# A change to a kernel

A Trainium2 kernel in Tile. Each change is traced through the code before it is run; then its result is given, and at the end why.

## The inputs

From the reference program:

~~~python
D_MODEL = 1024
BATCH = 1
SEQ = 2048
DEPTH = 1
ATTN_HEADS = 8
KV_HEADS = 2
Q_PER_KV = ATTN_HEADS // KV_HEADS
HEAD_DIM = 64
D_ATTN = ATTN_HEADS * HEAD_DIM
D_KV = KV_HEADS * HEAD_DIM
WINDOW = 128
BLOCK = 128
NUM_BUCKETS = 32
MAX_DISTANCE = 128
D_SSM = 512
SSM_GROUP = 16
N_SSM_GROUPS = D_SSM // SSM_GROUP
SSM_STATE = 64
N_DIRS = 2
N_BRANCHES = 2
EPS = 1e-6
NEG_INF = -1e30
D_IN = D_ATTN + 2 * D_KV + D_ATTN + 2 * D_SSM + N_BRANCHES * D_MODEL
SPLITS = (D_ATTN,
          D_ATTN + D_KV,
          D_ATTN + 2 * D_KV,
          2 * D_ATTN + 2 * D_KV,
          2 * D_ATTN + 2 * D_KV + D_SSM,
          2 * D_ATTN + 2 * D_KV + 2 * D_SSM)
kernel_name = "hybrid_gated_swa_s5_block"
_drawn_inputs = setup_inputs
def setup_inputs(seed: int = 0) -> dict:
    key = jax.random.key(seed)
    ks = jax.random.split(key, 24)
    nrm = lambda k, shape, scale: jax.random.normal(k, shape, jnp.float32) * scale
    L, G, P, C = DEPTH, N_SSM_GROUPS, SSM_STATE, SSM_GROUP
    a_im_init = math.pi * jnp.arange(P, dtype=jnp.float32)
    return {
        "x": nrm(ks[0], (BATCH, SEQ, D_MODEL), 1.0),
        "norm_gain": 1.0 + nrm(ks[1], (L, D_MODEL), 0.02),
        "w_in": nrm(ks[2], (L, D_MODEL, D_IN), D_MODEL ** -0.5),
        "b_gate": nrm(ks[3], (L, N_BRANCHES * D_MODEL), 0.02),
        "attn_sink": nrm(ks[4], (L, ATTN_HEADS), 0.5),
        "rel_bias_table": nrm(ks[5], (NUM_BUCKETS, ATTN_HEADS), 0.5),
        "ssm_a_re": -0.5 + nrm(ks[6], (L, N_DIRS, G, P), 0.01),
        "ssm_a_im": a_im_init + nrm(ks[7], (L, N_DIRS, G, P), 0.01),
        "ssm_log_dt": jax.random.uniform(ks[8], (L, N_DIRS, G), jnp.float32,
                                         math.log(1e-3), math.log(1e-1)),
        "ssm_b_re": nrm(ks[9], (L, N_DIRS, G, P, C), (2 * C) ** -0.5),
        "ssm_b_im": nrm(ks[10], (L, N_DIRS, G, P, C), (2 * C) ** -0.5),
        "ssm_c_re": nrm(ks[11], (L, N_DIRS, G, C, P), (2 * P) ** -0.5),
        "ssm_c_im": nrm(ks[12], (L, N_DIRS, G, C, P), (2 * P) ** -0.5),
        "ssm_d": nrm(ks[13], (L, D_SSM), 1.0),
        "w_glu": nrm(ks[14], (L, D_SSM, D_SSM), D_SSM ** -0.5),
        "b_glu": nrm(ks[15], (L, D_SSM), 0.02),
        "w_branch_attn": nrm(ks[16], (L, D_ATTN, D_MODEL), D_ATTN ** -0.5),
        "w_branch_ssm": nrm(ks[17], (L, D_SSM, D_MODEL), D_SSM ** -0.5),
        "w_out": nrm(ks[18], (L, D_MODEL, D_MODEL), D_MODEL ** -0.5),
        "final_norm_gain": 1.0 + nrm(ks[19], (D_MODEL,), 0.02),
    }
def setup_inputs(seed=0):
    import zlib
    import numpy as np
    out = dict(_drawn_inputs(seed))
    spreads = {}
    factors = {'norm_gain': 8.0,
     'b_gate': 21.74,
     'attn_sink': 8.0,
     'rel_bias_table': 3.25,
     'ssm_a_re': 64.0,
     'ssm_a_im': 46.2,
     'ssm_log_dt': 46.528,
     'ssm_b_re': 64.0,
     'ssm_b_im': 64.0,
     'ssm_c_re': 64.0,
     'ssm_c_im': 63.936,
     'b_glu': 40.097,
     'final_norm_gain': 8.044}
    for name, (base, spread) in spreads.items():
        noise = np.random.default_rng([zlib.crc32(name.encode()), seed]).standard_normal(out[name].shape)
        drawn = base * np.exp(spread * noise) if base else spread * noise
        out[name] = __import__('jax').numpy.asarray(drawn.astype(out[name].dtype))
    for name, factor in factors.items():
        out[name] = (out[name] * factor).astype(out[name].dtype)
    return out
~~~

## The kernel

This version passes the check below. Parts that the changes do not touch are left out, as marked.

~~~python
from contextlib import ExitStack
import concourse.bass as bass
import concourse.tile as tile
from concourse import mybir
from concourse._compat import with_exitstack
F32 = mybir.dt.float32
F32R = mybir.dt.float32r
I32 = mybir.dt.int32
BF16 = mybir.dt.bfloat16
AF = mybir.ActivationFunctionType
ALU = mybir.AluOpType
AX = mybir.AxisListType
PSUM = bass.MemoryType.PSUM
DRAM = bass.MemoryType.DRAM
S = 2048
D = 1024
KD = 8
BLK = 512
NBLK = 4
COL_Q, COL_K, COL_V, COL_ZA, COL_U, COL_ZS, COL_G = 0, 512, 640, 768, 1280, 1792, 2304
G, P, C, T = 32, 64, 16, 8
M = S // T
GB = 4
RATE1 = 1.336
RATEP = 2.2
RATE2 = 1.237
RATE3 = 1.499
WLAG = 2
WOP = 1
GELU_Q = 0.044715 ** 0.5
LAG = 3
# ... lines 32 to 41 left out
):
    nc = tc.nc
    V, A, Q, PE = nc.vector, nc.scalar, nc.gpsimd, nc.tensor
# ... lines 45 to 47 left out
    dram = ctx.enter_context(tc.tile_pool(name="dram", bufs=1, space=DRAM))
    def scratch(name, shape):
        if dbg and name in dbg:
            return dbg[name]
        return dram.tile(shape, F32, name=name)
# ... lines 53 to 62 left out
    bS = scratch("bS", [8, 512])
    zS = scratch("zS", [G // GB, 128, 15 * C])
    hS = scratch("hS", [2, 128, KD, BLK])
    const = ctx.enter_context(tc.tile_pool(name="const", bufs=1))
    wp = ctx.enter_context(tc.tile_pool(name="wp", bufs=1))
    h_pool = ctx.enter_context(ExitStack())
    stg = h_pool.enter_context(tc.tile_pool(name="stg", bufs=4))
    ps = ctx.enter_context(tc.tile_pool(name="ps", bufs=1, space=PSUM))
    PSB = {"pj": 3, "s1": 2, "s2": 2, "s3": 1}
    def bank(tag):
        return ps.tile([128, 512], F32, tag=tag, name=tag, bufs=PSB[tag])
    stores = []
    def store(dst, src):
        stores.append((1, dst, src))
    def flush(all_=False):
        keep = []
        for n, d, s in stores:
            if n <= 0 or all_:
                A.dma_start(out=d, in_=s)
            else:
                keep.append((n - 1, d, s))
        stores[:] = keep
    HALF = "half"
    sides = []
    laters = []
    def later(n, f):
        laters.append((n, f))
    def tick():
        flush()
        due = [f for n, f in laters if n <= 1]
        laters[:] = [(n - 1, f) for n, f in laters if n > 1]
        for f in due:
            f()
        turn()
    def turn():
        for sd in sides:
            if sd["done"]:
                continue
            sd["credit"] += 0.5 * sd["rate"]
            while sd["credit"] > 0.0:
                try:
                    sd["credit"] -= 0.5 if next(sd["gen"]) is HALF else 1.0
                except StopIteration:
                    sd["done"] = True
                    break
    def add_side(gen, rate=1.0):
        sd = {"gen": gen, "rate": rate, "credit": 0.0, "done": False}
        sides.append(sd)
        return sd
    def tick_side(sd):
        next(sd["gen"], None)
    def drain(sd):
        while not sd["done"]:
            tick()
    wraw = {}
    def load_w(key, src, kt, cols, tag="raw", bufs=2):
        r = wp.tile([128, KD, 128], F32, tag=tag, name="raw", bufs=bufs)
        v = r.rearrange("p k c -> p (k c)")[:, 0:kt * cols].rearrange("p (k c) -> p k c", k=kt)
        nc.sync.dma_start(out=v, in_=src.rearrange("(k p) c -> p k c", p=128))
        wraw[key] = v
    def low_part(eng, lo, r, hi):
        n = lo.shape[1]
        step = max(1, n // 4) if eng is Q else n
        for k in range(0, n, step):
            ks = slice(k, k + step)
            eng.tensor_tensor(lo[:, ks], r[:, ks], hi[:, ks].bitcast(F32), ALU.subtract)
    def split_w(key, kt, cols, tag="w", bufs=3, eng=Q):
        r = wraw.pop(key)
        res = []
        for nm in ("h", "l"):
            t = wp.tile([128, KD, 128], F32R, tag=tag + nm, name=tag + nm, bufs=bufs)
            res.append(t.rearrange("p k c -> p (k c)")[:, 0:kt * cols].rearrange("p (k c) -> p k c", k=kt))
        A.activation(res[0], r, AF.Copy)
        low_part(eng, res[1], r, res[0])
        return res
# ... lines 138 to 140 left out
    def wload_to(i):
        while wpos["load"] <= min(i, len(witems) - 1):
            r = wp.tile([128, KD, 128], F32, tag="raw", name="raw", bufs=2)
# ... lines 144 to 171 left out
    def wnext(ahead=1):
        wahead(1 + ahead)
        return wsplit.pop(0)
    def wahead(n):
        while len(wsplit) < n and wpos["split"] < len(witems):
            wsplit_next()
    def wpre():
        wload_to(1)
        wsplit_next()
    def mm3(pt, w, r, kt, start=True, stop=True):
        for k in range(kt):
            PE.matmul(pt, w[0][:, k], r[0][:, k], start=start and k == 0, stop=False)
            PE.matmul(pt, w[0][:, k], r[1][:, k], start=False, stop=False)
            PE.matmul(pt, w[1][:, k], r[0][:, k], start=False, stop=stop and k == kt - 1)
            if k == 3 and kt == KD:
                tick()
            elif k % 4 == 1:
                turn()
    ident = const.tile([128, 128], F32, name="ident")
    A.dma_start(out=ident, in_=c_ident)
    mhalf = const.tile([128, 4], F32, name="mhalf")
    V.memset(mhalf, -0.5)
    ngain = const.tile([128, KD], F32, name="ngain")
    A.dma_start(out=ngain, in_=norm_gain[0].rearrange("(k p) -> p k", p=128))
    hp = h_pool.enter_context(tc.tile_pool(name="hp", bufs=2))
    hblk = {}
    xt = {}
    def load_x(pool, b, tiles=range(4)):
        for i in tiles:
            t = pool.tile([128, D], F32, tag="x", name="x", bufs=8)
            nc.sync.dma_start(out=t, in_=x[b * BLK + i * 128:b * BLK + (i + 1) * 128, :])
            xt[b, i] = t
    def square(pool, b, i, ss):
        junk = pool.tile([128, D], BF16, tag="junk", name="junk", bufs=1)
        A.activation(junk, xt[b, i], AF.Square, accum_out=ss[:, i:i + 1])
    def stat(ss, rs, sl):
        V.tensor_scalar(rs[:, sl], ss[:, sl], 1.0 / D, 1e-6, ALU.mult, ALU.add)
        Q.tensor_tensor(rs[:, sl], rs[:, sl], mhalf[:, sl], ALU.pow)
    def make_h(pool, b):
        ss = pool.tile([128, 4], F32, tag="ss", name="ss", bufs=2)
        rs = pool.tile([128, 4], F32, tag="rs", name="rs", bufs=2)
# ... lines 213 to 219 left out
        for _ in range(3):
            yield
        hh = hp.tile([128, KD, BLK], F32R, tag="hh", name="hh")
        hl = hp.tile([128, KD, BLK], F32R, tag="hl", name="hl")
# ... lines 224 to 233 left out
    bg2 = const.tile([128, 16], F32, name="bg2")
    def load_bg2():
        A.dma_start(out=bg2, in_=b_gate[0].rearrange("(k p) -> p k", p=128))
        Q.tensor_scalar(bg2, bg2, 0.5, 1.0, ALU.mult, ALU.mult)
    def proj(kind, e, b, w):
        pt = bank("pj")
        mm3(pt, w, hblk[b], KD)
        evac(kind, e, b, pt)
    def start(pool, keys, wsplit, wt):
        ss = pool.tile([128, 4], F32, tag="ss", name="ss", bufs=2)
        rs = pool.tile([128, 4], F32, tag="rs", name="rs", bufs=2)
        def sq(i):
            square(pool, 0, i, ss)
            stat(ss, rs, slice(i, i + 1))
        def scale(i):
            V.tensor_scalar_mul(xt[0, i], xt[0, i], rs[:, i:i + 1])
# ... lines 250 to 254 left out
        hh = hp.tile([128, KD, BLK], F32R, tag="hh", name="hh")
        hl = hp.tile([128, KD, BLK], F32R, tag="hl", name="hl")
        hblk[0] = (hh, hl)
        pts = [bank("pj") for _ in keys]
        HB = BLK // 2
        def hk(k, c):
            pt = bank(("s1", "s2")[k % 2])[:, 0:HB]
            for i in range(2):
                PE.transpose(pt[:, i * 128:(i + 1) * 128], xt[0, c * 2 + i][:, k * 128:(k + 1) * 128], ident)
            cs = slice(c * HB, (c + 1) * HB)
            A.activation(hh[:, k, cs], pt, AF.Copy, scale=ngain[:, k:k + 1])
            V.scalar_tensor_tensor(hl[:, k, cs], pt, ngain[:, k:k + 1], hh[:, k, cs].bitcast(F32), ALU.mult, ALU.subtract)
        def mm(i, c, k, wi, hi):
            cs = slice(c * HB, (c + 1) * HB)
            PE.matmul(
                pts[i][:, cs], wt[keys[i]][wi][:, k], hblk[0][hi][:, k, cs], start=k == 0 and wi == 0 and hi == 0,
                stop=k == KD - 1 and wi == 1,
            )
# ... lines 273 to 311 left out
    def evac(kind, e, b, pt):
        tok = slice(b * BLK, (b + 1) * BLK)
        st = stg.tile([128, BLK], F32, tag="st", name="st")
# ... lines 315 to 322 left out
        elif kind == "v":
            A.activation(st, pt, AF.Copy)
            def flip():
                p2 = bank("s2")
                for i in range(4):
                    PE.transpose(p2[:, i * 128:(i + 1) * 128], st[:, i * 128:(i + 1) * 128], ident)
                s2 = stg.tile([128, BLK], F32, tag="st", name="st")
                A.activation(s2, p2, AF.Copy)
                store(vS[tok, :].rearrange("(a p) c -> p a c", p=128), s2.rearrange("p (a c) -> p a c", a=4))
# ... lines 332 to 335 left out
        elif kind in ("za", "zs"):
            th = stg.tile([128, BLK], F32, tag="th", name="th", bufs=2)
            A.activation(th, pt, AF.Tanh, scale=0.5)
            V.scalar_tensor_tensor(st, th, 1.0, pt, ALU.add, ALU.mult)
            store((zaS if kind == "za" else zsS)[row, tok], st)
        else:
            A.activation(st, pt, AF.Tanh, scale=0.5, bias=bg2[:, e:e + 1])
            store(gS[row, tok], st)
        tick()
    BASE = {"q": COL_Q, "k": COL_K, "v": COL_V, "za": COL_ZA, "u": COL_U, "zs": COL_ZS, "g": COL_G}
    def wcols(kind, e):
        c0 = BASE[kind] + e * 128
        return w_in[:, c0:c0 + 128]
    prm_pool = ctx.enter_context(ExitStack())
    prm = prm_pool.enter_context(tc.tile_pool(name="prm", bufs=1))
    wi_re = prm.tile([128, G, T], F32, name="wi_re")
    wi_im = prm.tile([128, G, T], F32, name="wi_im")
    wo_re = prm.tile([128, G, T], F32, name="wo_re")
    wo_im = prm.tile([128, G, T], F32, name="wo_im")
    rho = prm.tile([128, G], F32, name="rho")
    el_re = prm.tile([128, G, 16], F32, name="el_re")
    el_im = prm.tile([128, G, 16], F32, name="el_im")
    eh_re = prm.tile([128, G, 8], F32, name="eh_re")
    eh_im = prm.tile([128, G, 8], F32, name="eh_im")
    bx_re = prm.tile([128, G + 1, C], F32, name="bx_re")
    bx_im = prm.tile([128, G + 1, C], F32, name="bx_im")
    bb_re, bb_im = bx_re[:, 0:G], bx_im[:, 0:G]
    cc_re = prm.tile([128, G, C], F32, name="cc_re")
    cc_im = prm.tile([128, G, C], F32, name="cc_im")
    dd = prm.tile([128, G // GB], F32, name="dd")
    eye = prm.tile([128, C], F32, name="eye")
    class Later:
        def __init__(self):
            self.ops = []
        def __getattr__(self, name):
            return lambda *a, **k: self.ops.append(lambda: getattr(nc.vector, name)(*a, **k))
    def ssm_params(pool):
        n_ = [0]
        def sm(shape=(128, G), dt=F32):
            n_[0] += 1
            return pool.tile(list(shape), dt, name=f"sm{n_[0]}")
# ... lines 377 to 387 left out
        craw = {}
        for i, src in enumerate((ssm_c_re, ssm_c_im)):
            craw[i] = sm((128, 4, 128))
            for d in range(2):
# ... lines 392 to 397 left out
        for t in (bx_re, bx_im):
            Q.memset(t[:, G:], 0.0)
        for g in range(GB):
            nc.sync.dma_start(out=dd[g * 32:g * 32 + C], in_=ssm_d[0].rearrange("(i g c) -> g c i", g=GB, c=C)[g])
        yield 0.5
        pt = bank("s2")
# ... lines 404 to 408 left out
        nc.vector.tensor_copy(ld, pt[:, 64:96])
        for i, dst in enumerate((cc_re, cc_im)):
            pt = bank("s2")
            for a in range(4):
# ... lines 413 to 415 left out
        V = Later()
        def tt(o, a, b, op):
            V.tensor_tensor(o, a, b, op)
            return o
        def ts(o, a, s1, s2, o1, o2):
            if s2 is None:
                V.tensor_scalar(o, a, s1, None, o1)
            else:
                V.tensor_scalar(o, a, s1, s2, o1, o2)
            return o
        def stt(o, a, s, b, o1, o2):
            V.scalar_tensor_tensor(o, a, s, b, o1, o2)
            return o
        MAGIC = 12582912.0
        def rnd(a, mul):
            o = ts(sm(), a, mul, MAGIC, ALU.mult, ALU.add)
            return ts(o, o, MAGIC, None, ALU.subtract, None)
        def horner(z, cs):
            o = ts(sm(), z, cs[0], cs[1], ALU.mult, ALU.add)
            for c_ in cs[2:]:
                tt(o, o, z, ALU.mult)
                ts(o, o, c_, None, ALU.add, None)
            return o
# ... lines 439 to 501 left out
        def cmul(or_, oi_, a, b):
            tt(t1, a[0], b[0], ALU.mult)
            tt(t2, a[1], b[1], ALU.mult)
            t3 = n3
            t4 = n4
            tt(t3, a[0], b[1], ALU.mult)
            tt(t4, a[1], b[0], ALU.mult)
            tt(or_, t1, t2, ALU.subtract)
            tt(oi_, t3, t4, ALU.add)
# ... lines 511 to 520 left out
        tb = [pool.tile([128, G, C], F32, tag=f"tb{i}", name=f"tb{i}") for i in range(4)]
# ... lines 522 to 526 left out
        tt(tb[3], bb_im, crb, ALU.mult)
        tt(bb_re, tb[0], tb[1], ALU.subtract)
        tt(bb_im, tb[2], tb[3], ALU.add)
        e8 = ts(sm(), xr, 8.0, None, ALU.mult, None)
# ... lines 531 to 537 left out
        for _ in range(2):
            cmul(cs, sn, w, w)
        lo = lambda i: (el_re[:, :, i], el_im[:, :, i])
        hi = lambda i: (eh_re[:, :, i], eh_im[:, :, i])
        cmul(*lo(1), w, w)
        def powers(re, im, n):
            m = 2
            while m < n:
                a = (re[:, :, m // 2], im[:, :, m // 2])
                cmul(re[:, :, m], im[:, :, m], a, a)
                k = m - 1
                x_ = [t[:, :, 1:m] for t in (re, im)]
                y_ = [t[:, :, m:m + 1].to_broadcast([128, G, k]) for t in (re, im)]
                t_ = [t[:, :, 0:k] for t in tb]
                tt(t_[0], x_[0], y_[0], ALU.mult)
                tt(t_[1], x_[1], y_[1], ALU.mult)
                tt(t_[2], x_[0], y_[1], ALU.mult)
                tt(t_[3], x_[1], y_[0], ALU.mult)
                tt(re[:, :, m + 1:2 * m], t_[0], t_[1], ALU.subtract)
                tt(im[:, :, m + 1:2 * m], t_[2], t_[3], ALU.add)
                m *= 2
        def unit(re, im, n):
            a, b = tb[0][:, :, 0:n], tb[1][:, :, 0:n]
            tt(a, re, re, ALU.mult)
            tt(b, im, im, ALU.mult)
            tt(a, a, b, ALU.add)
            ts(a, a, -0.5, 1.5, ALU.mult, ALU.add)
            tt(re, re, a, ALU.mult)
            tt(im, im, a, ALU.mult)
# ... lines 567 to 571 left out
        unit(eh_re, eh_im, 8)
        for n, op in enumerate(V.ops):
            op()
            if n % 6 == 5:
                yield
    def ssm(pool):
        f, b_ = slice(0, 64), slice(64, 128)
        st = {}
        raw_u = {}
        NB = G // GB
        sh = [128, GB, T, C]
        def bc(t, i, wide):
            return t[:, i * GB:(i + 1) * GB].unsqueeze(3 if wide else 2).to_broadcast(sh)
        def product(o, p, q, eng):
            for n, (a, b, c, d, op) in enumerate(
                ((p[0], q[0], p[1], q[1], ALU.subtract), (p[0], q[1], p[1], q[0], ALU.add))
            ):
                for g in range(0, o[n].shape[1], 2 if eng is Q else GB):
                    if eng is Q:
                        gs = slice(g, g + 2)
                        tmp = [pool.tile([128, 2, T, C], F32, tag=f"t{m}", name=f"t{m}") for m in range(2)]
                    else:
                        gs = slice(0, GB)
                        r = rtile().rearrange("p g r m -> p g (r m)")
                        tmp = [r[:, m].rearrange("p (g j c) -> p g j c", g=GB, c=C) for m in range(2)]
                    eng.tensor_tensor(tmp[0], a[:, gs], b[:, gs], ALU.mult)
                    eng.tensor_tensor(tmp[1], c[:, gs], d[:, gs], ALU.mult)
                    eng.tensor_tensor(o[n][:, gs], tmp[0], tmp[1], op)
        def rtile():
            return pool.tile([128, 2, 2, M], F32, tag="rt", name="rt")
        def table(o, i, p_re, p_im, q_re, q_im, eng):
            pr, pi, qr, qi = bc(p_re, i, 1), bc(p_im, i, 1), bc(q_re, i, 0), bc(q_im, i, 0)
            product(o, (pr, pi), (qr, qi), eng)
        def prep_w(i, eng=Q):
            o = [pool.tile(sh, F32, tag=f"wt{n}", name=f"wt{n}") for n in range(2)]
            st[i] = {"wt": o}
            table(o, i, wi_re, wi_im, bb_re, bb_im, eng)
        def prep_o(i, eng=Q):
            raw_o[i] = [pool.tile(sh, F32, tag=f"wo{n}", name=f"wo{n}") for n in range(2)]
            table(raw_o[i], i, wo_re, wo_im, cc_re, cc_im, eng)
        def prep_e(i, half):
            e = [pool.tile([128, 2, M], F32, tag=t, name=t, bufs=2) for t in ("ec", "es")]
            g = slice(i * GB + half * 2, i * GB + half * 2 + 2)
            fs = [128, 2, 8, 16]
            p = [t[:, g].unsqueeze(3).to_broadcast(fs) for t in (eh_re, eh_im)]
            q = [t[:, g].unsqueeze(2).to_broadcast(fs) for t in (el_re, el_im)]
            product([t[:, :, 127:255].rearrange("p g (a b) -> p g a b", b=16) for t in e], p, q, Q)
            ph[i, half] = e
        def mirror_e(i, half):
            for n, t in enumerate(ph[i, half]):
                A.activation(t[:, :, 126::-1], t[:, :, 128:255], AF.Copy, scale=1.0 - 2.0 * n)
        def parts(hi, lo, raw):
            A.activation(hi, raw, AF.Copy)
            V.tensor_tensor(lo, raw, hi.bitcast(F32), ALU.subtract)
            return hi, lo
        def split_o(i):
            st[i]["ws"] = [
                parts(*(pool.tile(sh, F32R, tag=f"ws{n}{t}", name=f"ws{n}{t}") for t in "hl"), r)
                for n, r in enumerate(raw_o.pop(i))
            ]
        def sign_o(i):
            wo = raw_o[i]
            A.activation(wo[1], wo[1], AF.Copy, scale=-1.0)
            ncc = pool.tile([128, GB, C], F32, tag="ncc", name="ncc")
            A.activation(ncc, cc_im[:, i * GB:(i + 1) * GB], AF.Copy, scale=-1.0)
            st[i]["ncc"] = ncc
        def chan(t, g):
            return bass.AP(tensor=t.tensor, offset=t.offset + g * C * T * M, ap=[[M, T], [T * M, C], [1, M]])
        def load_u(i, half):
            lo = pool.tile([128, 2, M], F32R, tag=f"U{half}l", name=f"U{half}l", bufs=2)
            raw = lo.bitcast(F32)
            for j in range(2):
                A.dma_start(out=raw[:, j], in_=chan(uS, i * GB + half * 2 + j))
            raw_u[i, half] = lo, raw
        def split_u(i, half):
            hi = pool.tile([128, 2, M], F32R, tag=f"U{half}h", name=f"U{half}h", bufs=2)
            st[i].setdefault("U", []).append(parts(hi, *raw_u.pop((i, half))))
        def split_m(i):
            st[i]["M"] = parts(pool.tile([128, GB, 128], F32R, tag="Mh", name="Mh"), *st[i].pop("m"))
        def mats(i):
            s = st[i]
            wt = s["wt"]
            W = s["W"] = [pool.tile([128, 2, GB, 128], F32R, tag=t, name=t) for t in ("Wh", "Wl")]
            def low(n, pt):
                wh, wl = (t[:, n].rearrange("p g c -> p (g c)") for t in W)
                V.tensor_tensor(wl, pt, wh.bitcast(F32), ALU.subtract)
            last = None
            for n in range(2):
                pt = bank("s2")
                for g in range(GB):
                    PE.transpose(pt[:, g * 128:(g + 1) * 128], wt[n][:, g].rearrange("p j c -> p (j c)"), ident)
                if n == 1:
                    low(0, last)
                A.activation(W[0][:, n].rearrange("p g c -> p (g c)"), pt, AF.Copy)
                last = pt
                yield
            low(1, last)
        def zmat(i):
            g0 = i * GB
            s = st[i]
            sign_o(i)
            yield
            wo = raw_o[i]
            Z = pool.tile([128, 15 * C], F32, tag="Z", name="Z")
            pf, pb = bank("s2"), bank("s2")
            def two(t, g):
                return t[:, g0 + g:g0 + g + 2].rearrange("p g c -> p (g c)")
            for d, pt, o0, c0 in ((f, pf, 16, 0), (b_, pb, 0, 16)):
                for n, bt in enumerate((bx_re, bx_im)):
                    for g in range(GB):
                        PE.matmul(
                            pt[g * 32:(g + 1) * 32, o0:o0 + 112], two(bt, g)[d],
                            wo[n][:, g].rearrange("p j c -> p (j c)")[d, c0:c0 + 112], start=n == 0, stop=n == 1,
                        )
                yield
            for n, (bt, ct) in enumerate(((bx_re, cc_re[:, g0:g0 + GB]), (bx_im, s["ncc"]))):
                for g in range(GB):
                    PE.matmul(pf[g * 32:(g + 1) * 32, 0:16], two(bt, g), ct[:, g], start=n == 0, stop=n == 1)
            V.tensor_copy(Z[:, 0:112], pb[:, 0:112])
            V.tensor_copy(Z[:, 112:240], pf[:, 0:128])
            V.scalar_tensor_tensor(Z[:, 112:128], eye, dd[:, i:i + 1], Z[:, 112:128], ALU.mult, ALU.add)
            s["z"] = Z
        def load_m(i):
            lo = pool.tile([128, GB, 128], F32R, tag="Ml", name="Ml")
            raw = lo.bitcast(F32)
            for g in range(GB):
                A.dma_start(
                    out=raw[:, g],
                    in_=bass.AP(
                        tensor=zS.tensor, offset=zS.offset + (i * 128 + g * 32) * 15 * C,
                        ap=[[C, T], [15 * C, C], [1, 128]],
                    ),
                )
            st[i]["m"] = (lo, raw)
        def inject(i, g):
            s = st[i]
            if g % 2 == 0:
                X = pool.tile([128, 2, 2, M], F32, tag="X", name="X", bufs=3)
                s.setdefault("X", {})[g // 2] = X
                V.memset(X[:, :, :, 0:1], 0.0)
            X = s["X"][g // 2][:, g % 2]
            pt = bank("s1").rearrange("p (r m) -> p r m", r=2)
            for n in range(2):
                for m, (a, b) in enumerate(((0, 0), (0, 1), (1, 0))):
                    PE.matmul(pt[:, n], s["W"][a][:, n, g], s["U"][g // 2][b][:, g % 2], start=m == 0, stop=m == 2)
            A.activation(X[f, :, 1:M], pt[f, :, 0:M - 1], AF.Copy)
            A.activation(X[b_, :, 1:M], pt[b_, :, M - 1:0:-1], AF.Copy)
        def rotate(i, half, back):
            X = st[i]["X"][half][:, :, :, 1:M]
            c, s_ = (t[:, :, 0:M - 1].unsqueeze(2).to_broadcast([128, 2, 2, M - 1]) for t in ph[i, half])
            t = rtile()[:, :, :, 1:M]
            V.tensor_tensor(t, X[:, :, ::-1], s_, ALU.mult)
            V.tensor_tensor(X, X, c, ALU.mult)
            for r in range(2):
                V.tensor_tensor(X[:, :, r], X[:, :, r], t[:, :, r], ALU.add if r == back else ALU.subtract)
        def scan(i, half):
            X = st[i]["X"][half]
            for j in range(2):
                g = i * GB + half * 2 + j
                for r in range(2):
                    v = X[:, j, r, 1:M]
                    V.tensor_tensor_scan(v, rho[:, g:g + 1].to_broadcast([128, M - 1]), v, 0.0, ALU.mult, ALU.add)
        def high_h(i, half):
            X = st[i]["X"][half]
            H = [pool.tile([128, 2, 2, M], F32R, tag=t, name=t) for t in ("Hh", "Hl")]
            st[i]["H"] = H, ((f, X[f]), (b_, X[b_, :, :, ::-1]))
            for rows, xv in st[i]["H"][1]:
                A.activation(H[0][rows], xv, AF.Copy)
        def low_h(i):
            H, xs = st[i]["H"]
            for rows, xv in xs:
                V.tensor_tensor(H[1][rows], xv, H[0][rows].bitcast(F32), ALU.subtract)
        def emit(i, half):
            s = st[i]
            H = s["H"][0]
            pt = bank("s1")
            for j in range(2):
                g = half * 2 + j
                o = pt[:, j * M:(j + 1) * M]
                for m, (a, b) in enumerate(((0, 0), (0, 1), (1, 0))):
                    PE.matmul(o, s["M"][a][:, g], s["U"][half][b][:, j], start=m == 0, stop=False)
                for n in range(2):
                    for m, (a, b) in enumerate(((0, 0), (0, 1), (1, 0))):
                        w = s["ws"][n][a][:, g].rearrange("p j c -> p (j c)")
                        PE.matmul(o, w, H[b][:, j, n], start=False, stop=n == 1 and m == 2)
                if j == 0:
                    yield
            Y = stg.tile([128, BLK], F32, tag="st", name="Y")
            A.activation(Y, pt, AF.Copy)
            for j in range(2):
                store(chan(yS, i * GB + half * 2 + j), Y[:, j * M:(j + 1) * M])
        def frame(i, zs):
            nx = i + 1 if i + 1 < NB else None
            nn = i + 2 if i + 2 < NB else None
            ms = mats(nx) if nx else None
            inject(i, 0)
            next(zs)
            yield
            inject(i, 1)
            next(zs, None)
            yield
            rotate(i, 0, 0)
            A.dma_start(out=zS[i], in_=st[i].pop("z"))
            inject(i, 2)
            yield
            scan(i, 0)
            inject(i, 3)
            yield
            rotate(i, 0, 1)
            load_m(i)
            if nx:
                next(ms)
            yield
            if nx:
                prep_e(nx, 0)
                next(ms)
            yield
            if nx:
                next(ms, None)
            if nn:
                prep_w(nn)
            split_o(i)
            yield
            split_m(i)
            high_h(i, 0)
            yield
            low_h(i)
            rotate(i, 1, 0)
            yield
            scan(i, 1)
            yield
            rotate(i, 1, 1)
            if nx:
                prep_e(nx, 1)
            yield
            yield from emit(i, 0)
            yield
            high_h(i, 1)
            yield
            low_h(i)
            if nx:
                mirror_e(nx, 0)
            yield
            if nx:
                prep_o(nx, V)
                split_u(nx, 0)
            yield
            yield from emit(i, 1)
            if nx:
                split_u(nx, 1)
                mirror_e(nx, 1)
                if nn:
                    load_u(nn, 0)
                    load_u(nn, 1)
                zn = zmat(nx)
                next(zn)
                yield
                next(zn)
                nz.append(zn)
                yield
            st.pop(i)
        raw_o, ph, nz = {}, {}, []
        load_u(0, 0)
        load_u(0, 1)
        prep_w(0, V)
        prep_e(0, 0)
        prep_e(0, 1)
        yield
        prep_o(0, V)
        yield
        yield from mats(0)
        split_u(0, 0)
        split_u(0, 1)
        zn = zmat(0)
        next(zn)
        mirror_e(0, 0)
        mirror_e(0, 1)
        yield
        next(zn)
        nz.append(zn)
        load_u(1, 0)
        load_u(1, 1)
        prep_w(1)
        yield
        for i in range(NB):
            yield from frame(i, nz.pop())
    def bias_vectors(pool):
        bv = pool.tile([8, 512], F32, tag="tb0", name="bv")
        oh = pool.tile([32, 512], F32, tag="tb1", name="oh")
        tab = pool.tile([32, 8], F32, name="tab")
        mk = pool.tile([8, 512], F32, tag="tb2", name="mk")
        A.dma_start(out=oh, in_=c_bucket)
        A.dma_start(out=mk, in_=c_mask)
        A.dma_start(out=tab, in_=rel_bias_table)
        def mm():
            pt = bank("s2")
            PE.matmul(pt[0:8], tab, oh, start=True, stop=True)
            V.tensor_tensor(bv, pt[0:8], mk, ALU.add)
        later(8, mm)
        later(10, lambda: A.dma_start(out=bS, in_=bv))
    def attention(pool, order):
        bias = pool.tile([128, 8, 384], F32, name="bias", tag="bias", bufs=1)
        nsk = pool.tile([128, 8], F32, tag="nsk", name="nsk", bufs=1)
        sk = pool.tile([128, 8], F32, tag="sk", name="sk", bufs=1)
        A.dma_start(out=sk, in_=attn_sink.partition_broadcast(128))
        V.tensor_scalar(nsk, sk, -1.0, None, ALU.mult)
        A.dma_start(out=bias, in_=bass.AP(tensor=bS.tensor, offset=bS.offset, ap=[[1, 128], [512, 8], [1, 384]]))
        kst = pool.tile([128, 2, 2, S], F32R, tag="kst", name="kst", bufs=1)
        vst = pool.tile([128, S // 128, 2, 128], F32R, tag="vst", name="vst", bufs=1)
        kv = {}
        def kv_load(n):
            tok = slice(n * 512, (n + 1) * 512)
            r = pool.tile([128, 4, 384], F32, tag="p", name="kvr", bufs=2).rearrange("p h c -> p (h c)")
            kr = r[:, 0:1024].rearrange("p (h t) -> p h t", h=2)
            vr = r[:, 1024:1536].rearrange("p (a h c) -> p a h c", a=4, h=2)
            A.dma_start(out=kr[0:64], in_=kS[:, tok].rearrange("(h p) t -> p h t", p=64))
            A.dma_start(out=vr, in_=vS[tok].rearrange("(a p) (h c) -> p a h c", p=128, h=2))
            kv[n] = (kr, vr)
        kv_load(3)
        kv_load(2)
        for _ in range(4):
            yield
        for n in range(3, -1, -1):
            tok = slice(n * 512, (n + 1) * 512)
            kr, vr = kv.pop(n)
            ka, kb = kst[:, 0, :, tok], kst[:, 1, :, tok]
            vh = vst[:, n * 4:(n + 1) * 4, :, 0:64]
# ... lines 899 to 901 left out
            A.activation(vh, vr, AF.Copy)
            V.tensor_tensor(ka[64:128], kr[0:64], ka[0:64].bitcast(F32), ALU.subtract)
            V.tensor_tensor(kb[0:64], kr[0:64], ka[0:64].bitcast(F32), ALU.subtract)
            V.tensor_tensor(vst[:, n * 4:(n + 1) * 4, :, 64:128], vr, vh.bitcast(F32), ALU.subtract)
            yield
            yield
# ... lines 908 to 911 left out
        def load(u):
            n, kv = u
            qr = pool.tile([64, 4, 128], F32, tag="qr", name="qr", bufs=2)
            A.dma_start(
                out=qr, in_=qS[kv * 256:(kv + 1) * 256, n * 128:(n + 1) * 128].rearrange("(h p) t -> p h t", p=64)
            )
            st[u] = dict(qr=qr)
        def loadz(u):
            n, kv = u
            za = pool.tile([128, 2, 128], F32, tag="za", name="za", bufs=2)
            A.dma_start(
                out=za, in_=zaS[kv * 256:(kv + 1) * 256, n * 128:(n + 1) * 128].rearrange("(h p) t -> p h t", p=128)
            )
            st[u]["za"] = za
        def qsplit(u):
            s = st[u]
            qs = pool.tile([128, 4, 128], F32R, tag="qs", name="qs", bufs=2)
            A.activation(qs[0:64], s["qr"], AF.Copy)
            V.tensor_tensor(qs[64:128], s["qr"], qs[0:64].bitcast(F32), ALU.subtract)
            s["qs"] = qs
            n, kv = u
            k0, k1 = max(n - 1, 0), min(n + 2, S // 128)
            s["k"] = (k0, k1)
            s["w"] = (k1 - k0) * 128
            s["p"] = pool.tile([128, 4, 384], F32, tag="p", name="p", bufs=2)
            s["sml"] = pool.tile([128, 8, 4], F32, tag="sml", name="sml", bufs=3)
# ... lines 938 to 965 left out
        def norm(u, half):
            s = st[u]
            w, p = s["w"], s["p"]
            hs = slice(half * 2, half * 2 + 2)
            mx, nm, es, den, rec = (s["sml"][:, i, hs] for i in range(5))
            V.tensor_tensor(den, den, es, ALU.add)
            V.reciprocal(rec, den)
            for j in range(2):
                h = half * 2 + j
                V.tensor_scalar_mul(p[:, h, 0:w], p[:, h, 0:w], rec[:, j:j + 1])
        def trans(u, i):
            s = st[u]
            if i >= s["k"][1] - s["k"][0]:
                return
            pt = bank("s2")
            for h in range(4):
                PE.transpose(pt[:, h * 128:(h + 1) * 128], s["p"][:, h, i * 128:(i + 1) * 128], ident)
            ph = pool.tile([128, 512], F32R, tag="ph", name="ph", bufs=3)
            pl = pool.tile([128, 512], F32R, tag="pl", name="pl", bufs=3)
            A.activation(ph, pt, AF.Copy)
            s[i] = (ph, pl)
            return lambda: V.tensor_tensor(pl, pt, ph.bitcast(F32), ALU.subtract)
        def values(u, i):
            n, kv = u
            s = st[u]
            nk = s["k"][1] - s["k"][0]
            if i >= nk:
                return
            if i == 0:
                s["po"] = bank("s3")
            for r, t in enumerate(s[i]):
                PE.matmul(
                    s["po"], vst[:, s["k"][0] + i, kv], t, start=i == 0 and r == 0, stop=i == nk - 1 and r == 1
                )
        def gather(u):
            po = st[u]["po"]
            st[u]["up"] = up = pool.tile([64, 4, 128], F32, tag="up", name="up", bufs=1)
            A.activation(up, po[64:128].rearrange("p (h t) -> p h t", h=4), AF.Copy)
        def result(u):
            n, kv = u
            s = st.pop(u)
            po, up = s["po"], s["up"]
            ob = pool.tile([128, 2, 128], F32, tag="ob", name="ob", bufs=2)
            pv = po[0:64].rearrange("p (h t) -> p h t", h=4)
            for par in range(2):
                V.tensor_tensor(ob[par * 64:(par + 1) * 64], pv[:, par::2], up[:, par::2], ALU.add)
            V.scalar_tensor_tensor(ob, ob, 0.5, s["za"], ALU.mult, ALU.mult)
            late.append((aS[kv * 256:(kv + 1) * 256, n * 128:(n + 1) * 128].rearrange("(h p) t -> p h t", p=128), ob))
        def put():
            if late:
                d_, o_ = late.pop()
                A.dma_start(out=d_, in_=o_)
        while "q1" not in ready:
            yield
        NU = len(order)
# ... lines 1021 to 1026 left out
        def unit(i):
            return order[i] if 0 <= i < NU else None
# ... lines 1029 to 1071 left out
    with tc.manual_schedule():
# ... lines 1073 to 1075 left out
        BO = (2, 3, 1, 0)
        wo = {}
        def wo_load(n, k, r):
            nc.sync.dma_start(
                out=r, in_=w_out[0, k * 128:(k + 2) * 128, n * BLK:(n + 1) * BLK].rearrange("(k p) c -> p k c", p=128)
            )
        def h_split(b, k, r):
            if k == 0:
                hblk[b] = [hp.tile([128, KD, BLK], F32R, tag=t, name=t) for t in ("hh", "hl")]
            hh, hl = hblk[b]
            ks = slice(k, k + 2)
            A.activation(hh[:, ks], r, AF.Copy)
            for j in range(2):
                for c in range(2):
                    cs = slice(c * 256, (c + 1) * 256)
                    Q.tensor_tensor(hl[:, k + j, cs], r[:, j, cs], hh[:, k + j, cs].bitcast(F32), ALU.subtract)
        def wo_split(n, k, r, eng):
            if (0, n) not in wo:
                wo[0, n] = hp.tile([128, KD, BLK], F32R, tag="hh", name="woh")
                wo[1, n] = hp.tile([128, KD, BLK], F32R, tag="hl", name="wol")
# ... lines 1096 to 1121 left out
        xp = s1.enter_context(tc.tile_pool(name="xp", bufs=1))
        wI = s1.enter_context(tc.tile_pool(name="wI", bufs=1))
        s2 = ExitStack()
        hx = s2.enter_context(tc.tile_pool(name="hx", bufs=1))
        wlist = [("u", 0), ("u", 1), ("u", 2), ("u", 3), ("k", 0), ("v", 0)]
        wt = {}
        def wsplit1(key):
            if len(wt) < 3:
                wt[key] = split_w(key, KD, 128)
                return
            r = wraw.pop(key)
            th = wI.tile([128, KD, 128], F32R, name=f"wh{key[0]}{key[1]}")
            tl = wI.tile([128, KD, 128], F32R, name=f"wl{key[0]}{key[1]}")
            A.activation(th, r, AF.Copy)
            low_part(Q, tl, r, th)
            wt[key] = (th, tl)
        def spill(b, k):
            ks = slice(k, k + 2)
            t = hx.tile([128, 2, BLK], F32, tag="hx", name="hx", bufs=2)
            for j in range(2):
                for c in range(2):
                    cs = slice(c * 256, (c + 1) * 256)
                    hi, lo = (hblk[b][n][:, k + j, cs].bitcast(F32) for n in range(2))
                    Q.tensor_tensor(t[:, j, cs], hi, lo, ALU.add)
            store(hS[b, :, ks], t)
# ... lines 1147 to 1150 left out
        for b in range(NBLK):
            gen = None
            for i, key in enumerate(wlist):
# ... lines 1154 to 1161 left out
                if b == 2 and i == 1:
                    s2.close()
                    spool = s1.enter_context(tc.tile_pool(name="spool", bufs=1))
# ... lines 1165 to 1194 left out
        def chain():
            with tc.tile_pool(name="sp", bufs=1) as sp:
                yield from ssm(sp)
            prm_pool.close()
            with tc.tile_pool(name="ap", bufs=1) as ap:
                yield from attention(ap, order)
            open_final()
            yield from gelu_prep(BO[0], 0)
            yield from attn_prep(BO[0], 0)
            load_zs(BO[0], 0)
            load_zs(BO[0], 1)
        GC = 0.7978845608028654
        fin = {}
        def open_final():
            fp = fin["fp"] = ctx.enter_context(tc.tile_pool(name="fp", bufs=1))
            bgl = fin["bgl"] = fp.tile([128, 4], F32, name="bgl")
            A.dma_start(out=bgl, in_=b_glu[0].rearrange("(k p) -> p k", p=128))
            V.tensor_scalar(bgl, bgl, 0.5, None, ALU.mult)
            fg = fin["fg"] = fp.tile([128, D], F32, name="fg")
            A.dma_start(out=fg, in_=final_norm_gain.partition_broadcast(128))
        def ftile(shape, dt, tag, name, bufs=1):
            return fin["fp"].tile(shape, dt, tag=tag, name=name, bufs=bufs)
        def gtile(name):
            return stg.tile([128, BLK], F32, tag="st", name=name)
        def ttile(name):
            return stg.tile([128, BLK], F32, tag="th", name=name, bufs=2)
# ... lines 1221 to 1225 left out
            def ld(e):
                t = ftile([128, D], F32, "xr", "yt", 3)
                y = t[:, 0:BLK].rearrange("p (j m) -> p j m", j=T)
                A.dma_start(out=y, in_=yS[e * 128:(e + 1) * 128, :, b * 64:(b + 1) * 64])
                ta = t[:, BLK:D]
                tl[e] = (y.rearrange("p j m -> p m j"), ta, ta.rearrange("p (m j) -> p m j", j=T))
            def g0(e):
                yv, ta, tav = tl[e]
                A.activation(tav, yv, AF.Square, scale=GELU_Q)
            def g1(e):
                yv, ta, tav = tl[e]
                V.scalar_tensor_tensor(tav, tav, 1.0, yv, ALU.add, ALU.mult)
            def g2(e):
                yv, ta, tav = tl[e]
                A.activation(ta, ta, AF.Tanh, scale=GC)
            def g3(e):
                yv, ta, tav = tl[e]
                V.scalar_tensor_tensor(tav, tav, 1.0, yv, ALU.add, ALU.mult)
                A.activation(gh[:, e], ta, AF.Copy)
            def g4(e):
                yv, ta, tav = tl.pop(e)
                V.tensor_tensor(gl[:, e], ta, gh[:, e].bitcast(F32), ALU.subtract)
            def g12(e):
                g1(e)
                g2(e)
# ... lines 1251 to 1268 left out
            def ld(e):
                ar[e] = gtile("ar")
                A.dma_start(out=ar[e], in_=aS[e * 128:(e + 1) * 128, tok])
# ... lines 1272 to 1285 left out
        def load_zs(b, e):
            zst[b, e] = gtile("zs")
            A.dma_start(out=zst[b, e], in_=zsS[e * 128:(e + 1) * 128, b * BLK:(b + 1) * BLK])
        def load_gt(b, e):
            gts[b, e] = []
            for n in range(2):
                gt = gtile("gt")
                A.dma_start(out=gt, in_=gS[n * D + e * 128:n * D + (e + 1) * 128, b * BLK:(b + 1) * BLK])
                gts[b, e].append(gt)
# ... lines 1295 to 1344 left out
                    def low(e=e, r=m):
                        V.scalar_tensor_tensor(ml[e], r, 0.5, mh[e].bitcast(F32), ALU.mult, ALU.subtract)
# ... lines 1347 to 1361 left out
        def load_xr(b, t, q=None):
            r0 = b * BLK + t * 128
            xrs[b, t] = ftile([128, D], F32, "xr", "xr", 3)
            (q or nc.sync).dma_start(out=xrs[b, t], in_=x[r0:r0 + 128, :])
# ... lines 1366 to 1410 left out
            def f1():
                jk = ttile("jk").bitcast(BF16)
                A.activation(jk, xr, AF.Square, accum_out=sm[:, 0:1])
            def f2():
                V.tensor_scalar(sm[:, 1:2], sm[:, 0:1], 1.0 / D, 1e-6, ALU.mult, ALU.add)
                Q.tensor_tensor(sm[:, 1:2], sm[:, 1:2], mhalf[:, 0:1], ALU.pow)
            def f3():
                V.scalar_tensor_tensor(xr, xr, sm[:, 1:2], fin["fg"], ALU.mult, ALU.mult)
            def f4():
                A.dma_start(out=out[r0:r0 + 128, :], in_=xr)
# ... lines 1421 to 1474 left out
_INS = ['x', 'norm_gain', 'w_in', 'b_gate', 'attn_sink', 'rel_bias_table', 'ssm_a_re', 'ssm_a_im',
        'ssm_log_dt', 'ssm_b_re', 'ssm_b_im', 'ssm_c_re', 'ssm_c_im', 'ssm_d', 'w_glu', 'b_glu',
        'w_branch_attn', 'w_branch_ssm', 'w_out', 'final_norm_gain']
_OUTS = [((1, 2048, 1024), 'float32')]
def _consts():
# ... lines 1480 to 1491 left out
    return [("c_ident", ident), ("c_bucket", bucket), ("c_mask", mask), ("c_eye", _np.tile(ident[:16, :16], (8, 1)))]
def kernel(**inputs):
# ... lines 1494 to 1500 left out
    for name, a in [(n, _np.ascontiguousarray(inputs[n])) for n in _INS] + _consts():
        arrays[f"in_{name}_dram"] = a
        args.append(nc.dram_tensor(f"in_{name}_dram", a.shape, _mybir.dt.from_np(a.dtype), kind="ExternalInput").ap())
    for i, (shape, dtype) in enumerate(_OUTS):
        dt = _mybir.dt.from_np(_np.dtype(dtype))
        args.append(nc.dram_tensor(f"out_{i}_dram", shape, dt, kind="ExternalOutput").ap())
# ... lines 1507 to 1512 left out
~~~

## The check

Each version is built for the chip and then run in the instruction-level simulator with its race detector on. The run must end, and the outputs must be finite and agree with the reference within bounds. A version can fail by a data race, a semaphore race, a deadlock, NaN or inf, wrong values, a read of memory that it has not written, or a refusal by the build. The simulator fills memory that was never written with NaN and refuses most reads of bytes that still belong to an earlier tile. Tile gives a tile its slot at its first write; tiles of one tag take their slots in the order in which the code first writes them, while other ready work may be reordered; a deadlock over slots is found when the kernel is built.

## Change 1, to the kernel above

~~~diff
--- before.py
+++ after.py
@@ -22,7 +22,7 @@
 M = S // T
 GB = 4
 RATE1 = 1.336
-RATEP = 2.2
+RATEP = 2.6
 RATE2 = 1.237
 RATE3 = 1.499
 WLAG = 2
@@ -399,7 +399,8 @@
             Q.memset(t[:, G:], 0.0)
         for g in range(GB):
             nc.sync.dma_start(out=dd[g * 32:g * 32 + C], in_=ssm_d[0].rearrange("(i g c) -> g c i", g=GB, c=C)[g])
-        yield 0.5
+        for _ in range(9):
+            yield
         pt = bank("s2")
         for i in range(3):
             PE.transpose(pt[:, i * 32:(i + 1) * 32], raw[:, i], ident[0:32, 0:32])
@@ -582,21 +583,33 @@
         sh = [128, GB, T, C]
         def bc(t, i, wide):
             return t[:, i * GB:(i + 1) * GB].unsqueeze(3 if wide else 2).to_broadcast(sh)
+        work = []
         def product(o, p, q, eng):
-            for n, (a, b, c, d, op) in enumerate(
-                ((p[0], q[0], p[1], q[1], ALU.subtract), (p[0], q[1], p[1], q[0], ALU.add))
-            ):
-                for g in range(0, o[n].shape[1], 2 if eng is Q else GB):
+            def part(n, a, b, c, d, op, gs):
+                if eng is Q:
+                    tmp = [pool.tile([128, 2, T, C], F32, tag=f"t{m}", name=f"t{m}") for m in range(2)]
+                else:
+                    r = rtile().rearrange("p g r m -> p g (r m)")
+                    tmp = [r[:, m].rearrange("p (g j c) -> p g j c", g=GB, c=C) for m in range(2)]
+                eng.tensor_tensor(tmp[0], a[:, gs], b[:, gs], ALU.mult)
+                eng.tensor_tensor(tmp[1], c[:, gs], d[:, gs], ALU.mult)
+                eng.tensor_tensor(o[n][:, gs], tmp[0], tmp[1], op)
+            for n, x_ in enumerate(((p[0], q[0], p[1], q[1], ALU.subtract), (p[0], q[1], p[1], q[0], ALU.add))):
+                w = 2 if eng is Q else GB
+                for g in range(0, o[n].shape[1], w):
                     if eng is Q:
-                        gs = slice(g, g + 2)
-                        tmp = [pool.tile([128, 2, T, C], F32, tag=f"t{m}", name=f"t{m}") for m in range(2)]
+                        work.append(lambda n=n, x_=x_, g=g: part(n, *x_, slice(g, g + w)))
                     else:
-                        gs = slice(0, GB)
-                        r = rtile().rearrange("p g r m -> p g (r m)")
-                        tmp = [r[:, m].rearrange("p (g j c) -> p g j c", g=GB, c=C) for m in range(2)]
-                    eng.tensor_tensor(tmp[0], a[:, gs], b[:, gs], ALU.mult)
-                    eng.tensor_tensor(tmp[1], c[:, gs], d[:, gs], ALU.mult)
-                    eng.tensor_tensor(o[n][:, gs], tmp[0], tmp[1], op)
+                        part(n, *x_, slice(g, g + w))
+        def drain_work():
+            while work:
+                work.pop(0)()
+        count = [0]
+        def slot():
+            count[0] += 1
+            if count[0] % 2 == 0 and work:
+                work.pop(0)()
+            yield
         def rtile():
             return pool.tile([128, 2, 2, M], F32, tag="rt", name="rt")
         def table(o, i, p_re, p_im, q_re, q_im, eng):
@@ -687,8 +700,8 @@
             for n, (bt, ct) in enumerate(((bx_re, cc_re[:, g0:g0 + GB]), (bx_im, s["ncc"]))):
                 for g in range(GB):
                     PE.matmul(pf[g * 32:(g + 1) * 32, 0:16], two(bt, g), ct[:, g], start=n == 0, stop=n == 1)
-            V.tensor_copy(Z[:, 0:112], pb[:, 0:112])
-            V.tensor_copy(Z[:, 112:240], pf[:, 0:128])
+            A.activation(Z[:, 0:112], pb[:, 0:112], AF.Copy)
+            A.activation(Z[:, 112:240], pf[:, 0:128], AF.Copy)
             V.scalar_tensor_tensor(Z[:, 112:128], eye, dd[:, i:i + 1], Z[:, 112:128], ALU.mult, ALU.add)
             s["z"] = Z
         def load_m(i):
@@ -760,101 +773,98 @@
             A.activation(Y, pt, AF.Copy)
             for j in range(2):
                 store(chan(yS, i * GB + half * 2 + j), Y[:, j * M:(j + 1) * M])
-        def frame(i, zs):
+        def frame(i):
             nx = i + 1 if i + 1 < NB else None
             nn = i + 2 if i + 2 < NB else None
             ms = mats(nx) if nx else None
+            zs = zmat(i)
             inject(i, 0)
+            yield from slot()
             next(zs)
-            yield
             inject(i, 1)
+            yield from slot()
+            rotate(i, 0, 0)
+            next(zs)
+            inject(i, 2)
+            yield from slot()
+            scan(i, 0)
+            next(zs)
+            inject(i, 3)
+            if i > 0:
+                mirror_e(i, 1)
+            yield from slot()
             next(zs, None)
-            yield
-            rotate(i, 0, 0)
+            rotate(i, 0, 1)
+            if nx:
+                prep_e(nx, 0)
+            yield from slot()
             A.dma_start(out=zS[i], in_=st[i].pop("z"))
-            inject(i, 2)
-            yield
-            scan(i, 0)
-            inject(i, 3)
-            yield
-            rotate(i, 0, 1)
-            load_m(i)
             if nx:
                 next(ms)
-            yield
+            yield from slot()
             if nx:
-                prep_e(nx, 0)
                 next(ms)
-            yield
+            split_o(i)
+            yield from slot()
+            load_m(i)
+            high_h(i, 0)
             if nx:
                 next(ms, None)
             if nn:
                 prep_w(nn)
-            split_o(i)
-            yield
-            split_m(i)
-            high_h(i, 0)
-            yield
+            yield from slot()
             low_h(i)
             rotate(i, 1, 0)
-            yield
+            yield from slot()
+            split_m(i)
             scan(i, 1)
-            yield
+            yield from slot()
             rotate(i, 1, 1)
             if nx:
                 prep_e(nx, 1)
-            yield
+            yield from slot()
+            yield from slot()
             yield from emit(i, 0)
-            yield
+            yield from slot()
             high_h(i, 1)
-            yield
+            yield from slot()
             low_h(i)
             if nx:
                 mirror_e(nx, 0)
-            yield
+            yield from slot()
             if nx:
                 prep_o(nx, V)
                 split_u(nx, 0)
-            yield
+            yield from slot()
             yield from emit(i, 1)
             if nx:
                 split_u(nx, 1)
-                mirror_e(nx, 1)
-                if nn:
-                    load_u(nn, 0)
-                    load_u(nn, 1)
-                zn = zmat(nx)
-                next(zn)
-                yield
-                next(zn)
-                nz.append(zn)
-                yield
+            if nn:
+                load_u(nn, 0)
+                load_u(nn, 1)
             st.pop(i)
-        raw_o, ph, nz = {}, {}, []
+            yield from slot()
+        raw_o, ph = {}, {}
         load_u(0, 0)
         load_u(0, 1)
         prep_w(0, V)
         prep_e(0, 0)
         prep_e(0, 1)
+        drain_work()
         yield
         prep_o(0, V)
         yield
         yield from mats(0)
         split_u(0, 0)
         split_u(0, 1)
-        zn = zmat(0)
-        next(zn)
         mirror_e(0, 0)
         mirror_e(0, 1)
-        yield
-        next(zn)
-        nz.append(zn)
         load_u(1, 0)
         load_u(1, 1)
         prep_w(1)
         yield
         for i in range(NB):
-            yield from frame(i, nz.pop())
+            yield from frame(i)
     def bias_vectors(pool):
         bv = pool.tile([8, 512], F32, tag="tb0", name="bv")
         oh = pool.tile([32, 512], F32, tag="tb1", name="oh")
~~~

### Trace

1. Hunks in order.
 - `RATEP` goes from 2.2 to 2.6. It is a pacing constant only.
 - `ssm_params`: `yield 0.5` becomes nine plain yields before the first `bank("s2")`.
 - `product`: GpSimd parts are no longer issued at once. They are appended to a list `work`. New names are `part`, `drain_work`, `count` and `slot`. Tags touched are `t0`/`t1` and `rt`, plus the outputs `wt0`/`wt1`, `wo0`/`wo1` and `ec`/`es`.
 - `zmat`: two copies PSUM to `Z` move from VectorE to ScalarE.
 - `frame`: `zmat(i)` now runs inside frame i, every yield becomes `slot()`, `mirror_e(i, 1)` moves into the next frame, and several calls move.
 - Prelude: one `drain_work()` after the two `prep_e(0, ...)`. `zmat(0)` leaves the prelude, and `prep_w(1)` stays after the drain.

2. `RATEP` and the nine yields. In `turn` a bare yield costs 1.0, and a `yield 0.5` would cost 1.0 there too, because only `HALF` is compared. The reads after it (`raw`, `ident`) have their writers earlier in the code, although the loads of `raw` are in left-out lines. More delay before a read removes no writer.

3. The closures in `product`. `lambda n=n, x_=x_, g=g: part(n, *x_, slice(g, g + w))` binds n, x_ and g; `w` is a cell of that one call and stays 2 whenever `eng is Q`. `part` keeps its own `o` and `eng`. So each item is a correct piece of arithmetic, whenever it is issued. For VectorE, `w = GB = 4` and shape[1] is 4, so there is one part per n, at once, as before.

4. Number of items per call. `prep_w` has `o` of shape `[128, 4, 8, 16]`: g = 0 and 2 for n = 0, then g = 0 and 2 for n = 1, which makes four items. `prep_e` passes views of shape `[128, 2, 8, 16]`: one item for n = 0 (`ec`), one for n = 1 (`es`). Each frame therefore queues up to 4 + 2 + 2 = 8 items.

5. Rate of consumption. `slot` does `count[0] += 1` and pops one item only when the count is even. A frame holds 17 slot calls: after inject 0, 1, 2 and 3 (slots 1 to 4), after `rotate(i, 0, 1)`/`prep_e` (5), after the zS store and first `next(ms)` (6), after `split_o` (7), after `prep_w(nn)` (8), after `low_h`/`rotate` (9), after `scan(i, 1)` (10), two after `prep_e(nx, 1)` (11, 12), after `emit(i, 0)` (13), `high_h` (14), `mirror_e(nx, 0)` (15), `prep_o` (16), the end (17). The yield inside `emit` is plain and pops nothing. The question is whether each item is issued before its reader.

6. Prelude. `prep_e(0, 0)` and `prep_e(0, 1)` queue 4 items, and `drain_work()` issues all four. `mirror_e(0, ...)` follows, so those reads have writers. `prep_w(0, V)` is immediate, so `mats(0)` is served. Then `prep_w(1)` uses the default `eng=Q`: it queues W1a (n 0, g 0), W1b (n 0, g 2), W1c (n 1, g 0), W1d (n 1, g 2). Nothing drains them. `count[0]` is 0.

7. Frame 0 by hand, nx = 1.
 - Slot 1: odd, nothing. Slot 2: W1a. Slot 3: nothing. Slot 4: W1b.
 - `prep_e(1, 0)` queues E0a and E0b behind W1c and W1d. Slot 5: nothing.
 - First `next(ms)`: `mats(1)` with n = 0 transposes `wt[0][:, g]` for g = 0 to 3. W1a and W1b wrote all of it.
 - Slot 6: W1c, so `wt1` has g 0 and 1.
 - Second `next(ms)`: n = 1, `for g in range(GB): PE.transpose(..., wt[n][:, g]..., ident)` reads `wt[1]` at g = 0, 1, 2 and 3.
 - Slot 7: odd, nothing. Slot 8: W1d.
 So the transposes for g = 2 and 3 are traced before the item that writes `wt[1][:, 2:4]`.

8. Could those bytes be valid all the same? `prep_w(1)` makes a new tile under tag `wt1`. The pool is `sp` with bufs=1, so its slot is the one that the `wt1` of i = 0 held. W1c is the first write of the new tile and gives it the slot. Columns g 2 and 3 then still hold the earlier tile's data, group 0's table. No line writes them before the PE reads. Dependencies follow trace order: W1d, traced later, becomes a write that waits for the read, so no wait can rescue it. The simulator refuses this read. Nothing depends on timing; the order is fixed by the Python code.

9. The second consumer, `prep_e`. Before slot 8, `prep_w(2)` queues W2a to W2d; slot 8 takes W1d, 10 E0a, 12 E0b. `mirror_e(1, 0)` sits before slot 15, so E0 is written in time. `prep_e(1, 1)` is queued before slot 11, behind W2. Slots 14 and 16 take W2a and W2b. Frame 1 starts at count 18: its slot 1 takes W2c, its slot 3 (count 20) W2d, its slot 5 (count 22) E1a. But `mirror_e(i, 1)` runs before slot 4 of frame 1 and reads `t[:, :, 128:255]` of a tile that nothing has written. A second fault of the same kind, later than step 7.

10. `zmat` on ScalarE. PSUM is readable by ScalarE, `Z` is fp32 in SBUF, and 112 and 128 columns match. The `scalar_tensor_tensor` on `Z[:, 112:128]` comes after in the code and Tile orders it. Legal.

11. The z chain: the fourth `next(zs, None)` precedes slot 5 and sets `s["z"]`; `st[i].pop("z")` follows slot 5, `load_m(i)` follows slot 7, `split_m(i)` slot 9. `sign_o(i)` precedes `split_o(i)`, which pops `raw_o`. Order kept by the code.

12. PSUM tag `s2`, 2 slots. `pf` and `pb` are taken at the second `next(zs)` and released after the fourth, which is before the first `next(ms)` takes an `s2` bank. Whether another generator takes `s2` between those slots rests on lines left out, so a deadlock there is neither shown nor excluded. The other tiles reached by deferred parts (`ec`/`es`, bufs=2; `t0`/`t1`) wait only on readers earlier in the code, so no slot cycle shows in what is printed.

13. Weighing. The certain fault met first is step 7: in frame 0 the PE transposes half of `wt1` for group block 1 while it still holds the previous tile's bytes. Step 9 adds a read of a wholly unwritten tile in frame 1. A build deadlock over `s2` is only a possibility. The forecast is a refused read of another tile's data.

Verdict before the run: it reads memory that it has not written, or goes out of bounds (chance of passing: 3 in 100).

### Result

The version read memory that it had not written, or went out of bounds.

~~~text
RuntimeError: Attempt to read data for sbuf tensor ec_2206 (id: 267) accessed memory that's potentially conflicting with
  - ec_1777 (line 626, id: 198)
~~~

## Trying a fix

Step 9 names this fault: `ec_2206` fits the `ec` tile of `prep_e(1, 1)`, read by `mirror_e(1, 1)` while E1a is still queued; `ec_1777` is then that of `prep_e(0, 1)`. The every-second-slot pop causes it, and step 7's late W1d too; every slot must issue one part.

~~~diff
--- before.py
+++ after.py
@@ -605,8 +605,6 @@
             while work:
                 work.pop(0)()
-        count = [0]
         def slot():
-            count[0] += 1
-            if count[0] % 2 == 0 and work:
+            if work:
                 work.pop(0)()
             yield
~~~

Slots 1 to 4 now issue the four `wt` parts before the first `next(ms)`; slots 5 and 6 issue E0, 8 to 11 the next `wt`, 12 and 13 E1, so the queue is empty before each frame ends. Each new `ec` or `wt` write still follows the old tile's last reader. No yield or PSUM bank moves. A different fault later in the run, hidden by this one, is the remaining risk. Chance of passing: 88 in 100.

The patched version passed the check.

The run confirms that the check passes; it does not test the `ec` and `wt1` cases apart, and the patched version was not run on a chip. The patch cures both orders and gives up the alternate-slot spacing; work is still issued one part per slot. "every slot must issue one part" is too strong: each part need only be issued before its first reader. The try's slots 1 to 4 issue parts in frame 0 alone; each later frame finds its `wt` parts already issued. No other printed reader remains ahead of its parts.

## Why change 1 failed

The rule that decides is the check's own: the simulator refuses most reads of bytes that still belong to an earlier tile, and Tile builds its waits from code order, so a write issued later cannot serve an earlier read. In the passing kernel `product` issued its instructions at once, which protected the same reads. A chip would be harmed (not run): the mirror would copy stale phases.

The trace in hindsight. The forecast reached the outcome with its main cause on the wrong tile: step 7's `wt1` was ranked first, while the message names `ec`, the tile of step 9's second fault. Step 9's count holds.

Step 7's order is right by the code, and the patched version removes it, but no message confirms a refusal there. False: step 8, "The simulator refuses this read", and, as a forecast of the refusal, step 13, "The certain fault met first is step 7"; the refusal reported is on `ec`.

Step 12's open deadlock doubt is settled for this build: a program was produced. Its "`pf` and `pb` are taken at the second `next(zs)`" is false for `pb`, which is first written, and so given its slot, at the third; nothing turns on it.

To carry over. When immediate instructions become a queue that is popped later, count pushes and pops up to each reader, across the frame boundary.
